# A change to a kernel

A Trainium2 kernel in raw Bass. Each change is traced through the code before it is run; then its result is given, and at the end why.

## The inputs

From the reference program:

~~~python
D_MODEL = 1024
BATCH = 1
SEQ = 512
DEPTH = 1
DEC_BATCH = 8
DEC_SEQ = 4
PAST_LEN = 4096
PAGE_SIZE = 128
GLA_HEADS = 4
GLA_DV = D_MODEL // (2 * GLA_HEADS)
GLA_DK = GLA_DV // 2
GLA_RANK = 16
GLA_TAU = 16.0
GLA_CHUNK = 64
GLA_WIDTH = GLA_HEADS * GLA_DV
NSA_HEADS = 8
NSA_KV_HEADS = 2
NSA_GROUP = NSA_HEADS // NSA_KV_HEADS
NSA_HEAD_DIM = D_MODEL // (2 * NSA_HEADS)
NSA_WIDTH = NSA_HEADS * NSA_HEAD_DIM
CMP_BLK = 32
CMP_STRIDE = 16
CMP_HIDDEN = 2 * NSA_HEAD_DIM
SLC_BLK = 64
SLC_TOP_N = 16
WINDOW = 512
NSA_QBLK = 64
FORCE_BONUS = 1e4
NEG = -1e30
MIX_WIDTH = GLA_WIDTH + NSA_WIDTH
D_FF = -(-8 * D_MODEL // (3 * 256)) * 256
ALPHA = (2 * DEPTH) ** 0.25
BETA = (8 * DEPTH) ** -0.25
KV_W = 2 * NSA_KV_HEADS * NSA_HEAD_DIM
IN_SIZES = (GLA_HEADS * GLA_DK, GLA_HEADS * GLA_DK, GLA_WIDTH, GLA_RANK, GLA_WIDTH,
            NSA_WIDTH, KV_W, KV_W, KV_W, 3 * NSA_HEADS)
IN_WIDTH = sum(IN_SIZES)
IN_SPLITS = tuple(int(v) for v in np.cumsum(IN_SIZES)[:-1])
~~~

The reference program's inputs, by name, type and shape:

~~~text
x_prompt: float32 [1, 512, 1024]
x_sample: float32 [8, 4, 1024]
state_gla: float32 [1, 8, 4, 64, 128]
cache_cmp_kv: float32 [1, 320, 128, 2, 2, 64]
cache_slc_kv: float32 [1, 320, 128, 2, 2, 64]
cache_win_kv: float32 [1, 8, 512, 2, 2, 64]
page_table: int32 [8, 32]
c_prompt: float32 [1, 1024]
c_sample: float32 [8, 1024]
ln_in_g: float32 [1024]
ln_in_b: float32 [1024]
w_ada: float32 [1, 1024, 6144]
b_ada: float32 [1, 6144]
w_in: float32 [1, 1024, 2856]
gla_w_a2: float32 [1, 16, 256]
gla_b_a: float32 [1, 256]
gla_norm_g: float32 [1, 128]
cmp_pe: float32 [1, 32, 2, 64]
cmp_w1: float32 [1, 2, 2048, 128]
cmp_b1: float32 [1, 2, 128]
cmp_w2: float32 [1, 2, 128, 64]
w_o: float32 [1, 1024, 1024]
ln1_g: float32 [1, 1024]
ln1_b: float32 [1, 1024]
w_ffn_in: float32 [1, 1024, 5632]
w_ffn_out: float32 [1, 2816, 1024]
ln2_g: float32 [1, 1024]
ln2_b: float32 [1, 1024]
~~~

## The kernel

This version passes the check below. Parts that the changes do not touch are left out, as marked.

~~~python
from contextlib import ExitStack
import concourse.bass as bass
from concourse import mybir
ALU = mybir.AluOpType
ACT = mybir.ActivationFunctionType
F32 = mybir.dt.float32
I32 = mybir.dt.int32
U32 = mybir.dt.uint32
AX = mybir.AxisListType
P = 128
D = 1024
KD = D // P
LP = 512
TT = LP // P
DB, DS = 8, 4
LS = DB * DS
NT = LP + LS
HALF = NT // 2
NC = 1 + DB
# ... lines 20 to 42 left out
NQ = 32
NG = P // NQ
# ... lines 45 to 57 left out
RING, SLOT = 4, 2 * P * KD
N_ADA1, N_IN, N_ADA3, N_O, N_F1, N_F2 = 8, 12, 4, 4, 22, 16
S_IN = N_ADA1
TURNS = N_IN // RING
S_O = S_IN + 2 * N_IN
S_ADA3 = S_O + N_O
S_F1 = S_ADA3 + N_ADA3
S_F2 = S_F1 + N_F1
def build(nc, a, out):
    (y_t, gla_p, gla_s, cmp_p, cmp_s, slc_p, slc_s, win_p, win_s) = out
    gate_scr = nc.dram_tensor("gate_scr", (LS, R, G, 3), F32, kind="Internal").ap()
    with ExitStack() as ctx:
# ... lines 70 to 72 left out
        def sem(name):
            if name not in sems:
                sems[name] = ctx.enter_context(nc.semaphore(name))
            return sems[name]
# ... lines 77 to 79 left out
        W1 = sb("w1", [P, 2, 2, JP, HID])
        RR = sb("ringreg", [P, RING * SLOT])
        RC = sb("creg", [P, SPAN * KVW])
        RS = sb("sreg", [P, SPAN * KVW + 4 * KVW])
        X = RX[:, :].rearrange("p (k t) -> p k t", k=KD)
        XC = RM[:, :].rearrange("p (k t) -> p k t", k=KD)
        MIXT = XC
        U = RC[:, 0:KD * NT].rearrange("p (k t) -> p k t", k=KD)
        xsum = RC[:, 0:NT]
        SQ = RS[:, 0:KD * NT].rearrange("p (k t) -> p k t", k=KD)
        Z = RZ[:, :].rearrange("p (k t) -> p k t", k=ZT)
        HT = Z
        ring = [RR[:, s * SLOT:(s + 1) * SLOT] for s in range(RING)]
        wslot = [r.rearrange("p (k c) -> p k c", k=KD) for r in ring]
        wslot1 = [r.rearrange("p (k h c) -> p k h c", k=KD, h=2) for r in ring]
        ident = sb("ident", [P, P])
        ones = sb("ones", [P, P])
        pen = sb("pen", [P, P])
        mod = sb("mod", [P, 6, KD, NC])
# ... lines 99 to 104 left out
        rstd = sb("rstd", [P, NT])
# ... lines 106 to 139 left out
        PS = ctx.enter_context(nc.psum_tensor("PS", [P, 8, 512], F32))
        dense = [PS[:, 4 + 2 * b:6 + 2 * b, 0:HALF] for b in range(2)]
        stat = [PS[:, 2 * b:2 * b + 2, 0:HALF] for b in range(2)]
        out_acc = stat + dense
        QW = NT // NG
        rows4 = rstd[:, 0:QW]
        def quarters(t):
            return t.rearrange("p (q t) -> p q t", q=NG)
        def halves(t):
            return t.rearrange("p (h t) -> p h t", h=2)
# ... lines 150 to 201 left out
        KT = RZ[:, 0:SPAN * P]
        KTW = RZ[:, 4096:4096 + WIN]
# ... lines 204 to 224 left out
        QT = KD // 2
        TW = RM[:, :].rearrange("p (n k t) -> p n k t", n=4, k=QT)
        SW = W1[:, :, :, :, :].rearrange("p a b j x -> p (a b j x)").rearrange("p (s n k x) -> p s n k x", s=2, n=4, k=QT)
        SWI = RS[:, 0:2 * 4 * QT * P].rearrange("p (s n k x) -> p s n k x", s=2, n=4, k=QT)
        IB = [[RS[:, 4864 + (4 * s + n) * HALF:4864 + (4 * s + n + 1) * HALF] for n in range(4)] for s in range(2)]
        def pair_banks(n):
            return [2 + 3 * (n % 2) + m for m in range(3)]
        FB = [[RS[:, (9 * s + n) * HALF:(9 * s + n + 1) * HALF] for n in range(5)] for s in range(2)]
        FU, FW = ([RS[:, (9 * s + n) * HALF:(9 * s + n + 2) * HALF] for s in range(2)] for n in (5, 7))
        FT = [RS[:, (18 + 2 * s) * HALF:(20 + 2 * s) * HALF] for s in range(2)]
        ff_banks = ((5, 3, 4), (0, 1, 2))
        NPAIR = ZT // 2
        ISUM = {"u2": 1, "u3": 2, "z22": 3, "z12": 4, "z21": 5}
        FSUM = {"u2": 1, "w1": 2, "u3": 3, "up2": 4, "g2": 5, "up1": 6, "w2": 7}
        def ff_sums(i, k, name):
            return i * 7 * RING + 7 * k + FSUM[name] + 5 * NPAIR
        KH = KF // 2
        LH, WH = KH * HALF, KH * P
# ... lines 243 to 250 left out
        HB = [[HT[:, a * KH:(a + 1) * KH, b * HALF:(b + 1) * HALF] for b in range(2)] for a in range(2)]
        T2 = [x.rearrange("p (k t) -> p k t", k=KH) for x in (RS[:, 22 * HALF:22 * HALF + LH], RM[:, 0:LH])]
        T2 = T2 + [HB[0][1], W1[:, :, :, :, :].rearrange("p a b j x -> p (a b j x)")[:, 0:LH].rearrange("p (k t) -> p k t", k=KH)]
# ... lines 254 to 271 left out
        def matmul(o, lhsT, rhs, start, stop, **kw):
            return nc.tensor.matmul(o, lhsT, rhs, start=start, stop=stop, **kw)
        block = ctx.enter_context(nc.Block())
        @block.sync
        def _(sp):
            for n in range(4):
                sp.dma_start(X[:, 2 * n:2 * n + 2, :], a["x_t"][:, 2 * n:2 * n + 2, :]).then_inc(sem(f"x_in{n}"), 16)
            def stretch(src, base, count, views):
                full = count // RING
                with sp.Fori(0, full) as i:
                    for k in range(RING):
                        sp.wait_ge(sem("weights_used"), i * (2 * RING) + 2 * (base + k - RING + 1))
                        s = (base + k) % RING
                        sp.dma_start(views[s], src[bass.ds(i * RING + k, 1)].rearrange("o p x -> p (o x)")
                                     ).then_inc(sem(f"ring_full{s}"), 16)
                for n in range(base + full * RING, base + count):
                    sp.wait_ge(sem("weights_used"), 2 * (n - RING + 1))
                    sp.dma_start(views[n % RING], src[n - base]).then_inc(sem(f"ring_full{n % RING}"), 16)
            for n in range(RING):
                sp.dma_start(ring[n], a["w_ada"][n]).then_inc(sem(f"ring_full{n}"), 16)
            for n in range(RING, N_ADA1):
                sp.wait_ge(sem("weights_used"), 2 * (n - RING + 1))
                sp.dma_start(ring[n % RING], a["w_ada"][n]).then_inc(sem(f"ring_full{n % RING}"), 16)
# ... lines 295 to 297 left out
                        sp.wait_ge(sem("weights_used"), i * 16 + 2 * (n - RING + 1))
# ... lines 299 to 304 left out
            sp.wait_ge(sem("weights_used"), 2 * (n - RING + 1))
            sp.dma_start(ring[n % RING][:, 0:KD * MISC], a["w_misc"]).then_inc(sem(f"ring_full{n % RING}"), 16)
            sp.wait_ge(sem("weights_used"), 2 * (n - RING + 2))
            sp.dma_start(ring[(n + 1) % RING], a["w_ada"][N_ADA1 + N_IN - 1]).then_inc(sem(f"ring_full{(n + 1) % RING}"), 16)
            sp.wait_ge(sem("weights_used"), 2 * S_O)
# ... lines 310 to 344 left out
            batch(0, False)
            with sp.Fori(1, DB) as b:
# ... lines 347 to 354 stand in the diff
                elif n % RING == 0:
                    sp.wait_ge(sem("weights_used"), 2 * S_F2 + 8 * (n // RING - 1))
# ... lines 357 to 366 left out
        def _(pool):
# ... lines 368 to 421 left out
            nc.gpsimd.memset(rmask[:, LP:NT].rearrange("p (c i) -> p c i", i=DS)[:, :, 0:1], 0.0).then_inc(sem("rmask"), 1)
            us = U[:, :, LP:NT].rearrange("p (a k) (b q) -> p a k b q", a=2, q=DS)
# ... lines 424 to 432 stand in the diff
            pool.wait_ge(sem("ln_var"), 1)
            w = wslot[S_IN % RING].rearrange("p (a k) (h c) -> p a h k c", a=2, h=2)
            pool.wait_ge(sem(f"ring_full{S_IN % RING}"), 16 * (S_IN // RING + 1))
# ... lines 436 to 442 left out
            pool.dma_start(W1[:], a["w1"]).then_inc(sem("w1_in"), 16)
# ... lines 444 to 455 left out
            for lo in range(2):
                rows = slice(lo * DK, (lo + 1) * DK)
# ... lines 458 to 509 left out
            w = wslot1[S_F1 % RING].rearrange("p (a k) h c -> p a h k c", a=2)
            pool.wait_ge(sem(f"ring_full{S_F1 % RING}"), 16 * (S_F1 // RING + 1))
            for n, (o, x, y, op) in enumerate(block_sums([SW[:, 0, m] for m in range(4)], w[:, 0, 0], w[:, 1, 0], w[:, 0, 1], w[:, 1, 1])):
# ... lines 513 to 528 stand in the diff
                        pe.wait_ge(sem(f"x_in{k // 2}"), 16)
                    for h in range(2):
                        last = matmul(stat[0][:, h, :], ones[:, :], X[:, k, h * HALF:(h + 1) * HALF], k == 0, k == KD - 1)
                last.then_inc(sem("ln_mean"), 1)
            def ln_var(nth):
                for k in range(KD):
                    pe.wait_ge(sem("ln_sq"), nth * KD + k + 1)
                    for q in range(NG):
                        last = matmul(PS[q * NQ:(q + 1) * NQ, 2, 0:QW], ones[:, 0:NQ], SQ[:, k, q * QW:(q + 1) * QW], k == 0, k == KD - 1)
                last.then_inc(sem("ln_var"), 1)
            def ln_spread(nth):
# ... lines 540 to 545 stand in the diff
            def slot_ready_in_turn(n, i):
                pe.wait_ge(sem(f"ring_full{n % RING}"), i * 32 + 16 * (n // RING + 1))
            def ada(n, a_, bank, i=0):
                if a_ >= 2 or not isinstance(i, int):
                    pe.wait_ge(sem("ada_row"), i * 4 + a_ - 1)
                for c in range(KD):
                    q = c % NG
                    last = matmul(PS[q * NQ:(q + 1) * NQ, bank + a_ % 2, 0:2 * P], cs[:, c, :], wslot[n % RING][:, c, :],
                                  c < NG, c >= KD - NG)
                last.then_inc(sem("weights_used"), 2)
            def ada_turn(a_, bank):
                k = a_ % 4
                for f in range(2):
                    last = matmul(pmods(bank)[:, 2 * k + f, :], ada_rows[a_ % 2][:, f * P:(f + 1) * P], fold[:, :], True, True)
                last.then_inc(sem("ada_t"), 1)
# ... lines 561 to 577 left out
                    pe.wait_ge(sem("ada_row"), k)
# ... lines 579 to 581 left out
            def product(bank, w, src, start):
                for c in range(QT):
                    last = matmul(PS[:, bank, 0:HALF], w(c), src(c), start and c == 0, c == QT - 1, skip_group_check=not start)
                return last
            def row_turn(a_):
                k = a_ % 4
                pe.wait_ge(sem("ada_row"), a_ + 1)
# ... lines 589 to 593 left out
            def in_pair(n):
                a, b, c = pair_banks(n)
                slot = S_IN + 2 * n
                w = wslot[slot % RING]
                sw = SWI[:, n % 2]
                slot_ready(slot, 0, 0)
                def p2():
                    if n == 0:
                        pe.wait_ge(sem("ln_u"), KD // 2)
                        pe.wait_ge(sem("mod_one"), 3 + KD // 2)
                    pe.wait_ge(sem("blk_copy"), 2 * n + 1)
                    product(a, lambda q: w[:, QT + q, 0:P], lambda q: U[:, QT + q, 0:HALF], False).then_inc(sem("blk_prod"), 1)
# ... lines 606 to 611 left out
                last.then_inc(sem("blk_prod"), 1)
# ... lines 613 to 615 left out
                    pe.wait_ge(sem("blk_s"), 2)
                else:
                    pe.wait_ge(sem("blk_s"), 4 * n + 4)
                if n >= 2:
                    pe.wait_ge(sem("blk_sum"), 5 * (n - 2) + ISUM["z21"])
                product(b, lambda q: sw[:, 1, q, :], lambda q: TW[:, 1, q, :], True).then_inc(sem("blk_prod"), 1)
# ... lines 622 to 624 left out
                    pe.wait_ge(sem("blk_sum"), 5 * (n - 2) + ISUM["z12"])
                product(c, lambda q: sw[:, 0, q, :], lambda q: TW[:, 0, q, :], True).then_inc(sem("blk_prod"), 1)
                if n:
                    p2()
                pe.wait_ge(sem("blk_sum"), 5 * n + ISUM["u2"])
                if n == 0:
                    pe.wait_ge(sem("u_s"), 7)
                    pe.wait_ge(sem("blk_s"), 4)
                product(b, lambda q: sw[:, 2, q, :], lambda q: TW[:, 2, q, :], False).then_inc(sem("blk_prod"), 1)
                pe.wait_ge(sem("blk_copy"), 2 * n + 2)
                if n == 0:
                    pe.wait_ge(sem("u_s"), 8)
                product(c, lambda q: sw[:, 3, q, :], lambda q: U[:, QT + q, HALF:NT], False).then_inc(sem("blk_prod"), 1)
                pe.wait_ge(sem("blk_sum"), 5 * n + ISUM["u3"])
                product(b, lambda q: w[:, QT + q, P:2 * P], lambda q: TW[:, 3, q, :], False).then_inc(sem("weights_used"), 2)
# ... lines 640 to 644 left out
                    pe.wait_ge(sem("blk_sum"), 5 * (NPAIR - 2) + ISUM["z21"])
                    wm = ring[(S_IN + 2 * n) % RING][:, 0:KD * MISC].rearrange("p (k c) -> p k c", k=KD)
                    project(lambda c: wm[:, c, :], 1, U, MISC).then_inc(sem("weights_used"), 2)
# ... lines 648 to 653 left out
                last.then_inc(sem("weights_used"), 2)
            row_turn(N_ADA1 + N_IN - 1)
            pe.wait_ge(sem("dense_free"), NPAIR + 1)
            pe.wait_ge(sem("blk_sum"), 5 * NPAIR)
# ... lines 658 to 973 left out
            with pe.Fori(1, DB - 1) as b:
                batch(b, True, True)
# ... lines 976 to 1015 stand in the diff
                return last
            def ffn_in(i, slots):
                for k in slots:
                    a, b, c = ff_banks[k % 2]
                    w = wslot1[(S_F1 + k) % RING]
                    sw = SW[:, k % 2]
# ... lines 1022 to 1028 stand in the diff
                            last = matmul(PS[:, a, 0:HALF], w[:, q, 0, :], U[:, q, 0:HALF], q == 0, q == QT - 1)
                        last.then_inc(sem("blk_prod"), 1)
                    def p2():
                        if head:
# ... lines 1033 to 1050 stand in the diff
                        pe.wait_ge(sem("blk_s"), 4 * NPAIR + 4)
                    product(b, lambda q: sw[:, 2, q, :], lambda q: TW[:, 2, q, :], False).then_inc(sem("blk_prod"), 1)
                    pe.wait_ge(sem("blk_copy"), 2 * NPAIR + i * 2 * RING + 2 * k + 2)
                    product(c, lambda q: sw[:, 3, q, :], lambda q: U[:, QT + q, HALF:NT], False).then_inc(sem("blk_prod"), 1)
                    pe.wait_ge(sem("blk_sum"), ff_sums(i, k + 2, "u3"))
                    product(b, lambda q: w[:, QT + q, 1, :], lambda q: TW[:, 3, q, :], False).then_inc(sem("weights_used"), 2)
# ... lines 1057 to 1059 left out
                ffn_in(i, range(RING))
            ffn_in(full, range(N_F1 - full * RING))
            def long_product(bank, w, src, start, between=None, at=None):
# ... lines 1063 to 1085 stand in the diff
                def slot(m):
                    pe.wait_ge(*o2_in(n, m))
                def s3():
                    pe.wait_ge(sem("blk_s"), BW2 + 4 if n == 0 else BW2 + 3 + 4 * (n + 1))
                    long_product(d, S2k[3], HB[1][1], True).then_inc(sem("blk_prod"), 1)
# ... lines 1091 to 1095 left out
                    pe.wait_ge(sem("blk_sum"), BS2 + 6 * (n - 1))
                slot(0)
                long_product(a, w[0], HB[0][0], True).then_inc(sem("blk_prod"), 1)
                if n == 0:
                    pe.wait_ge(sem("h_ready"), N_F1)
                def p2(between=None):
                    slot(1)
                    pe.wait_ge(sem("blk_copy"), BC2 + n + 1)
                    long_product(a, w[1], HB[1][0], False, between, 6 if between else None).then_inc(sem("blk_prod"), 1)
                last_pair = n == KD // 2 - 1
# ... lines 1106 to 1117 left out
                if n == 0:
                    pe.wait_ge(sem("blk_s"), BW2 + 6)
                long_product(b, S2k[2], T2[2], False).then_inc(sem("blk_prod"), 1)
# ... lines 1121 to 1138 stand in the diff
            def link(ins):
                step[0] += 1
                ins.then_inc(sem("act_step"), 1)
                act.wait_ge(sem("act_step"), step[0])
            def ln_act(nth):
                for k in range(KD):
                    act.wait_ge(sem("ln_cent"), nth * KD + k + 1)
                    nc.scalar.activation(SQ[:, k, :], XC[:, k, :], ACT.Square).then_inc(sem("ln_sq"), 1)
                act.wait_ge(sem("ln_rec"), nth + 1)
                nc.scalar.activation(rows4, rows4, ACT.Sqrt).then_inc(sem("ln_rstd"), 1)
            def modulated(nth, chunk, tiles):
                for k in tiles:
                    act.wait_ge(sem("ln_h"), nth * KD + k + 1)
                    nc.scalar.activation(U[:, k, 0:LP], X[:, k, 0:LP], ACT.Identity, bias=mod[:, chunk, k, 0:1],
                                         scale=mod[:, chunk + 1, k, 0:1]).then_inc(sem("ln_u"), 1)
            def residual(nth, k):
                nc.scalar.activation(X[:, k, :], X[:, k, :], ACT.Identity, bias=lna[:, 2 * nth + 1, k:k + 1],
                                     scale=lna[:, 2 * nth, k:k + 1]).then_inc(sem("x_alpha"), 1)
# ... lines 1157 to 1163 left out
            for n in range(NPAIR):
                first, _, third = pair_banks(n)
                p1, u2, u3, p5 = IB[n % 2]
# ... lines 1167 to 1189 left out
            for t in range(TT + 1):
# ... lines 1191 to 1193 left out
                bank = 4 - 4 * (t % 2)
# ... lines 1195 to 1282 left out
            def hidden_in(b, c, waited):
# ... lines 1284 to 1286 left out
                nc.scalar.activation(HXS.rearrange("p g (n e) -> p g n e", e=2)[:, :, :, 1], middle(c), ACT.Identity,
                                     bias=cbias[:, c:c + 1]).then_inc(sem("cmp_mid"), 1)
# ... lines 1289 to 1298 left out
            def batch(b, odd, waited, more):
# ... lines 1300 to 1333 left out
                for n in range(9):
                    act.wait_ge(sem("kt_t"), b * 9 + n + 1)
                    dst = KT[:, (n - 1) * 512:n * 512] if n else KTW
# ... lines 1337 to 1345 left out
            with act.Fori(0, DB // 2 - 1) as i:
                batch(i * 2 + 1, 1, True, True)
# ... lines 1348 to 1363 stand in the diff
                    act.wait_ge(sem("blk_sum"), ff_sums(i, k + 2, "g2"))
                    nc.scalar.activation(FT[k % 2][:, HALF:NT], g2, ACT.Tanh, scale=0.5).then_inc(sem("ff_th"), 1)
                    if isinstance(i, int) and i == 0:
# ... lines 1367 to 1373 left out
                gate(i, RING)
            gate(full, N_F1 - full * RING)
# ... lines 1376 to 1400 stand in the diff
            step = [0]
            def link(ins):
                step[0] += 1
                ins.then_inc(sem("dve_step"), 1)
                dve.wait_ge(sem("dve_step"), step[0])
            def ada_row(a_, n, bank, i=0):
                dve.wait_ge(sem("weights_used"), i * 16 + 2 * n + 2)
# ... lines 1408 to 1431 stand in the diff
                nc.vector.scalar_tensor_tensor(out=cth, in0=mod[:, chunk + 1], scalar=1.0, in1=shift, op0=ALU.add, op1=ALU.mult).then_inc(sem("mod_one"), 1)
                nc.vector.scalar_tensor_tensor(out=mod[:, chunk + 1], in0=mod[:, chunk + 1], scalar=1.0, in1=gain, op0=ALU.add, op1=ALU.mult
# ... lines 1434 to 1436 left out
            def mod_copy(i, t, c, bank):
                dve.wait_ge(sem("ada_t"), i * 4 + t)
                nc.vector.tensor_tensor(mod[:, bass.ds(c, 1), :, :].rearrange("p o k c -> p (o k) c"), pmods(bank),
                                        bada[:, bass.ds(c, 1), :].rearrange("p o k -> p (o k)").unsqueeze(2).to_broadcast([P, KD, NC]),
                                        ALU.add).then_inc(sem("mod_free"), 1)
# ... lines 1442 to 1475 left out
            def sums(n, w):
# ... lines 1477 to 1849 left out
            batch(DB - 1, True, False)
            step[0] += SPER * DB
# ... lines 1852 to 1886 stand in the diff
            dve.wait_ge(sem("mod_free"), 7)
            def weight_sums(i, k):
                slot = (S_F1 + k) % RING
# ... lines 1890 to 1894 left out
            def hidden(i, n, more):
                for k in range(n):
                    a, b, c = (PS[:, m, 0:HALF] for m in ff_banks[k % 2])
# ... lines 1898 to 1904 stand in the diff
                    dve.wait_ge(sem("ff_th"), i * 2 * RING + 2 * k + 1)
                    nc.vector.scalar_tensor_tensor(out=gw[:, 0:HALF], in0=th[:, 0:HALF], scalar=1.0, in1=a, op0=ALU.add, op1=ALU.mult
                                                   ).then_inc(sem("blk_sum"), 1)
# ... lines 1908 to 1938 left out
            def residual_half(f, h, part):
                x, ga = X[:, f, :], mod[:, 5, f, :]
                lo, hi = ((0, HALF), (HALF, LP))[h]
                last = nc.vector.scalar_tensor_tensor(out=x[:, lo:hi], in0=part[:, 0:hi - lo], scalar=ga[:, 0:1], in1=x[:, lo:hi],
                                                      op0=ALU.mult, op1=ALU.add)
# ... lines 1944 to 1979 stand in the diff
            for m, (x, y) in ((1, (HB[1][1], T2[0])), (2, (HB[1][1], HB[0][1])), (3, (HB[1][0], T2[1]))):
                nc.vector.tensor_tensor(T2[m], x, y, ALU.subtract).then_inc(sem("blk_s"), 1)
                dve.wait_ge(sem("blk_s"), BW2 + 4 + m)
            for n in range(KD // 2):
                a, b, c, d = (PS[:, m, 0:HALF] for m in o2_banks[n % 2])
                p1 = o2p1[n % 2]
# ... lines 1986 to 1988 left out
                last_pair = n == KD // 2 - 1
# ... lines 1990 to 2004 left out
                if n:
                    dve.wait_ge(sem("blk_prod"), o2_product(n, "s3"))
# ... lines 2007 to 2026 stand in the diff
    import concourse.bacc as bacc
    from concourse import mybir as mb
    from concourse.bass_utils import run_bass_kernel_spmd
    v = {k: np.asarray(x) for k, x in inputs.items()}
    def rows(m):
        return m.reshape(-1, KD, P).transpose(2, 1, 0)
    def tiles(w, per):
# ... lines 2034 to 2079 left out
~~~

## The check

Each version is built for the chip and then run in the instruction-level simulator with its race detector on. The run must end, and the outputs must be finite and agree with the reference within bounds. A version can fail by a data race, a semaphore race, a deadlock, NaN or inf, wrong values, a read of memory that it has not written, or a refusal by the build. The simulator fills memory that was never written with NaN and refuses most reads of bytes that still belong to an earlier tile. The race detector takes semaphore waits and drains, with what follows from them, as order. Queue order serves between TensorE's matmuls and transposes, except in the row-tile case below; on another engine it does not order a compute instruction's write after an earlier compute instruction's read, whatever the distance. It also counts as data races, when nothing orders them, two engines on one PSUM bank and 32-partition quadrant, reads included; two matmuls from different row tiles of one tiling mode into one bank and quadrant; and two Pool instructions in which different Q7 cores both read or both write the same 16 partitions, the cores being counted from each operand's start partition. A wait on an engine's compute instruction covers its earlier compute instructions. Most reads of SBUF or PSUM bytes last written under another tensor's name are refused, padding included.

## Change 1, to the kernel above

~~~diff
--- before.py
+++ after.py
@@ -347,8 +347,22 @@
                 batch(b, True)
             sp.wait_ge(sem("seg_t"), 16 * DB)
             stretch(a["w_o"], S_O, N_O, ring)
-            stretch(a["w_ada"][N_ADA1 + N_IN:], S_ADA3, N_ADA3, ring)
-            stretch(a["w_f1"], S_F1, N_F1, ring)
+            def ada_load(k):
+                slot = (S_ADA3 + k) % RING
+                sp.wait_ge(sem("wo_tile"), KD + 2 * (k + 1))
+                sp.dma_start(ring[slot], a["w_ada"][N_ADA1 + N_IN + k]).then_inc(sem(f"ring_full{slot}"), 16)
+            def ffn_load(k):
+                slot = (S_F1 + k) % RING
+                sp.wait_ge(sem("weights_used"), 2 * (S_F1 + k - RING + 1))
+                sp.dma_start(ring[slot], a["w_f1"][k]).then_inc(sem(f"ring_full{slot}"), 16)
+            ada_load(0)
+            ada_load(1)
+            ffn_load(0)
+            ada_load(2)
+            ada_load(3)
+            for k in range(1, RING):
+                ffn_load(k)
+            stretch(a["w_f1"][RING:], S_F1 + RING, N_F1 - RING, ring)
             for n in range(N_F2):
                 if n < RING:
                     sp.wait_ge(sem("weights_used"), 2 * (S_F2 + n - RING + 1))
@@ -424,9 +438,9 @@
             xs = X[:, :, LP:NT].rearrange("p (a k) (b q) -> p a k b q", a=2, q=DS)
             ms = mod[:, :, :, 1:NC].rearrange("p c (a k) b -> p c a k b", a=2)
             shp = [P, QT, DB, DS]
-            def sample_u(nth, chunk, n):
+            def sample_u(turn, chunk, n):
                 for a_ in range(2):
-                    pool.wait_ge(sem("ln_h"), nth * KD + QT * (a_ + 1))
+                    pool.wait_ge(sem("ln_h"), turn * KD + QT * (a_ + 1))
                     nc.gpsimd.tensor_tensor(us[:, a_], xs[:, a_], ms[:, chunk + 1, a_].unsqueeze(3).to_broadcast(shp), ALU.mult).then_inc(sem("u_s"), 1)
                     pool.wait_ge(sem("u_s"), n + 2 * a_ + 1)
                     nc.gpsimd.tensor_tensor(us[:, a_], us[:, a_], ms[:, chunk, a_].unsqueeze(3).to_broadcast(shp), ALU.add).then_inc(sem("u_s"), 1)
@@ -513,16 +527,11 @@
                 nc.gpsimd.tensor_tensor(o, x, y, op).then_inc(sem("u_s"), 1)
                 pool.wait_ge(sem("u_s"), n + 9)
             pool.wait_ge(sem("mod_one"), 7 + KD // 2)
-            sample_u(1, 3, 12)
+            sample_u(2, 3, 12)
             pool.wait_ge(sem("h_ready"), KH)
             nc.gpsimd.tensor_tensor(T2[0], HB[0][1], HB[0][0], ALU.subtract).then_inc(sem("u_s"), 1)
         @block.tensor
         def _(pe):
-            def sum_mean(nth):
-                pe.wait_ge(sem("x_sum"), (KD + 1) if nth == 1 else 3 * KD + 2)
-                for h in range(2):
-                    last = matmul(stat[0][:, h, :], ones[:, :], xsum[:, h * HALF:(h + 1) * HALF], True, True)
-                last.then_inc(sem("ln_mean"), 1)
             def ln_mean():
                 for k in range(KD):
                     if k % 2 == 0:
@@ -540,6 +549,21 @@
                 pe.wait_ge(sem("ln_rstd"), nth + 1)
                 for q in range(NG):
                     last = matmul(PS[:, q, 0:QW], ones[q * NQ:q * NQ + 1, :], rows4[q * NQ:q * NQ + 1, :], True, True)
+                last.then_inc(sem("ln_bc"), 1)
+            def half_mean(h, turn, bank, sums):
+                pe.wait_ge(sem("x_sum"), sums)
+                matmul(PS[:, bank, 0:HALF], ones[:, :], xsum[:, h * HALF:(h + 1) * HALF], True, True).then_inc(sem("ln_mean"), 1)
+            def half_var(h, turn, bank):
+                for k in range(KD):
+                    pe.wait_ge(sem("ln_sq"), turn * KD + k + 1)
+                    for q in (2 * h, 2 * h + 1):
+                        last = matmul(PS[q * NQ:(q + 1) * NQ, bank, 0:QW], ones[:, 0:NQ], SQ[:, k, q * QW:(q + 1) * QW], k == 0, k == KD - 1)
+                last.then_inc(sem("ln_var"), 1)
+            def half_spread(h, turn, banks):
+                pe.wait_ge(sem("ln_rstd"), turn + 1)
+                for j, bank in enumerate(banks):
+                    q = 2 * h + j
+                    last = matmul(PS[:, bank, 0:QW], ones[q * NQ:q * NQ + 1, :], rows4[q * NQ:q * NQ + 1, :], True, True)
                 last.then_inc(sem("ln_bc"), 1)
             def slot_ready(base, i, k):
                 pe.wait_ge(sem(f"ring_full{(base + k) % RING}"), i * 16 + 16 * ((base + k) // RING + 1))
@@ -976,40 +1000,48 @@
             batch(DB - 1, True, False)
             cmp_values(DB - 1)
             pe.wait_ge(sem("sc_ev"), 4 * DB)
-            slot_ready(S_O, 0, 0)
-            for f in range(2):
+            def wo_tile(n, h):
+                bank = (0, 2, 4, 6)[n % 4] if h == 0 else (3, 2, 5)[n % 3]
+                if n % 2 == 0 and h == 0:
+                    slot_ready(S_O, 0, n // 2)
+                if h == 0 and n >= 4:
+                    pe.wait_ge(sem("res_free"), n - 3)
+                if h == 1:
+                    pe.wait_ge(sem("res_free"), KD + n - 2 if n >= 3 else KD - 2)
                 for c in range(KD):
-                    matmul(out_acc[f][:, 0, :], wslot[S_O % RING][:, c, f * P:(f + 1) * P], MIXT[:, c, 0:HALF], c == 0, c == KD - 1)
+                    last = matmul(PS[:, bank, 0:HALF], wslot[(S_O + n // 2) % RING][:, c, n % 2 * P:(n % 2 + 1) * P],
+                                  MIXT[:, c, h * HALF:(h + 1) * HALF], c == 0, c == KD - 1)
+                last.then_inc(sem("wo_tile"), 1)
+            first = N_ADA1 + N_IN
+            def late_ada(k):
+                slot_ready(S_ADA3 + k, 0, 0)
+                ada(S_ADA3 + k, first + k, 6)
+            def late_turn(k):
+                pe.wait_ge(sem("ada_row"), first + k + 1)
+                ada_turn(first + k, 4)
+            pe.sem_inc(sem("weights_used"), 2 * N_O)
+            for n in range(2):
+                wo_tile(n, 0)
             pe.wait_ge(sem("sc_exp"), 3 * DB)
             pe.wait_ge(sem("vc_ev"), DB)
             tail(DB - 1)
+            wo_tile(2, 0)
             pe.wait_ge(sem("o_rows"), DB)
             turn(DB - 1)
+            for n in range(3, KD):
+                wo_tile(n, 0)
             pe.wait_ge(sem("o_ev"), 2 * DB)
-            for k in range(N_O):
-                slot_ready(S_O, 0, k)
-                for f in range(2):
-                    n = 2 * k + f
-                    pe.wait_ge(sem("res_free"), n + 1)
-                    for c in range(KD):
-                        for h in range(0 if k else 1, 2):
-                            last = matmul(out_acc[n % 4][:, h, :], wslot[(S_O + k) % RING][:, c, f * P:(f + 1) * P],
-                                          MIXT[:, c, h * HALF:(h + 1) * HALF], c == 0, c == KD - 1)
-                    last.then_inc(sem("weights_used"), 1)
-            pe.wait_ge(sem("x_res"), KD)
-            sum_mean(1)
-            first = N_ADA1 + N_IN
-            for k in range(5):
-                if k < 4:
-                    slot_ready(S_ADA3 + k, 0, 0)
-                    ada(S_ADA3 + k, first + k, 6)
-                if k == 1:
-                    ln_var(1)
-                if k >= 1:
-                    pe.wait_ge(sem("ada_row"), first + k)
-                    ada_turn(first + k - 1, 4)
-                if k == 2:
-                    ln_spread(1)
+            for n in range(KD):
+                wo_tile(n, 1)
+                if n == 0:
+                    half_mean(0, 1, 0, 1 + KD)
+                if n == 2:
+                    half_var(0, 1, 1)
+                if n == 4:
+                    late_ada(0)
+                    half_spread(0, 1, (0, 1))
+                if n == 6:
+                    late_ada(1)
             def product(bank, w, src, start):
                 for c in range(QT):
                     last = matmul(PS[:, bank, 0:HALF], w(c), src(c), start and c == 0, c == QT - 1, skip_group_check=not start)
@@ -1022,7 +1054,10 @@
                     head = isinstance(i, int) and i == 0 and k == 0
                     slot_ready(S_F1, i, k)
                     def p1():
-                        pe.wait_ge(sem("blk_sum"), ff_sums(i, k, "w1"))
+                        if head:
+                            pe.wait_ge(sem("res_free"), 2 * KD - 2)
+                        else:
+                            pe.wait_ge(sem("blk_sum"), ff_sums(i, k, "w1"))
                         for q in range(QT):
                             if head:
                                 pe.wait_ge(sem("ln_u"), KD // 2 + q + 1)
@@ -1033,18 +1068,33 @@
                             pe.wait_ge(sem("ln_u"), KD // 2 + KD)
                         pe.wait_ge(sem("blk_copy"), 2 * NPAIR + i * 2 * RING + 2 * k + 1)
                         product(a, lambda q: w[:, QT + q, 0, :], lambda q: U[:, QT + q, 0:HALF], False).then_inc(sem("blk_prod"), 1)
+                    def s0():
+                        pe.wait_ge(sem("blk_sum"), ff_sums(i, k, "g2"))
+                        product(c, lambda q: sw[:, 0, q, :], lambda q: TW[:, 0, q, :], True).then_inc(sem("blk_prod"), 1)
+                    def s1():
+                        pe.wait_ge(sem("blk_sum"), ff_sums(i, k, "up1"))
+                        product(b, lambda q: sw[:, 1, q, :], lambda q: TW[:, 1, q, :], True).then_inc(sem("blk_prod"), 1)
                     p1()
                     if head:
+                        half_mean(1, 2, 0, 1 + 2 * KD)
                         p2()
+                        late_turn(0)
+                        late_turn(1)
+                        late_ada(2)
+                        half_var(1, 2, 1)
+                        late_turn(2)
+                        late_ada(3)
+                        half_spread(1, 2, (0, 1))
+                        late_turn(3)
                         pe.wait_ge(sem("u_s"), 12)
+                        pe.wait_ge(sem("blk_s"), 4 * NPAIR + 1)
+                        s0()
                         pe.wait_ge(sem("blk_s"), 4 * NPAIR + 2)
+                        s1()
                     else:
                         pe.wait_ge(sem("blk_s"), 4 * NPAIR + i * 4 * RING + 4 * k + 4)
-                    pe.wait_ge(sem("blk_sum"), ff_sums(i, k, "up1"))
-                    product(b, lambda q: sw[:, 1, q, :], lambda q: TW[:, 1, q, :], True).then_inc(sem("blk_prod"), 1)
-                    pe.wait_ge(sem("blk_sum"), ff_sums(i, k, "g2"))
-                    product(c, lambda q: sw[:, 0, q, :], lambda q: TW[:, 0, q, :], True).then_inc(sem("blk_prod"), 1)
-                    if not head:
+                        s1()
+                        s0()
                         p2()
                     pe.wait_ge(sem("blk_sum"), ff_sums(i, k + 2, "u2"))
                     if head:
@@ -1063,23 +1113,8 @@
                 for q in range(KH):
                     last = matmul(PS[:, bank, 0:HALF], w[:, q, :], src[:, q, :], start and q == 0, q == KH - 1, skip_group_check=not start)
                     if q == at:
-                        between(1)
+                        between()
                 return last
-            def half_mean(h):
-                pe.wait_ge(sem("x_sum"), 3 * KD + 2 - 2 * h)
-                matmul(PS[:, 3 + h, 0:HALF], ones[:, :], xsum[:, h * HALF:(h + 1) * HALF], True, True).then_inc(sem("ln_mean"), 1)
-            def half_var(h):
-                for k in range(KD):
-                    pe.wait_ge(sem("ln_sq"), (3 - h) * KD + k + 1)
-                    for q in (2 * h, 2 * h + 1):
-                        last = matmul(PS[q * NQ:(q + 1) * NQ, 5 + h, 0:QW], ones[:, 0:NQ], SQ[:, k, q * QW:(q + 1) * QW], k == 0, k == KD - 1)
-                last.then_inc(sem("ln_var"), 1)
-            def half_spread(h):
-                pe.wait_ge(sem("ln_rstd"), 4 - h)
-                for j in range(2):
-                    q = 2 * h + j
-                    last = matmul(PS[:, 6 * h + j, 0:QW], ones[q * NQ:q * NQ + 1, :], rows4[q * NQ:q * NQ + 1, :], True, True)
-                last.then_inc(sem("ln_bc"), 1)
             def ffn_out(n):
                 a, b, c, d = o2_banks[n % 2]
                 w = wpairk[n % 2]
@@ -1121,18 +1156,18 @@
                 if n:
                     s3()
                 if last_pair:
-                    p2(half_mean)
+                    p2(lambda: half_mean(1, 3, 4, 4 * KD))
                 pe.wait_ge(sem("blk_sum"), BS2 + 6 * n + (3 if n else 4))
                 if n == 0:
                     pe.wait_ge(sem("blk_s"), BW2 + 7)
                 slot(3)
-                long_product(b, w[3], T2[3], False, half_var if last_pair else None, 5 if last_pair else None).then_inc(sem("weights_used"), 8)
+                long_product(b, w[3], T2[3], False, (lambda: half_var(1, 3, 6)) if last_pair else None, 5 if last_pair else None).then_inc(sem("weights_used"), 8)
             for n in range(KD // 2):
                 ffn_out(n)
-            half_spread(1)
-            half_mean(0)
-            half_var(0)
-            half_spread(0)
+            half_spread(1, 3, (6, 7))
+            half_mean(0, 4, 3, 4 * KD + 2)
+            half_var(0, 4, 5)
+            half_spread(0, 4, (0, 1))
         @block.scalar
         def _(act):
             step = [0]
@@ -1348,16 +1383,35 @@
                 batch(i * 2 + 2, 0, True, True)
             batch(DB - 1, 1, True, False)
             exponentials_of(DB - 1)
-            ln_act(1)
+            def half_squares(h, turn):
+                t = slice(h * HALF, (h + 1) * HALF)
+                for k in range(KD):
+                    act.wait_ge(sem("ln_cent"), turn * KD + k + 1)
+                    nc.scalar.activation(SQ[:, k, t], XC[:, k, t], ACT.Square).then_inc(sem("ln_sq"), 1)
+            def half_root(h, turn):
+                r = rows4[h * 2 * NQ:(h + 1) * 2 * NQ, :]
+                act.wait_ge(sem("ln_rec"), turn + 1)
+                nc.scalar.activation(r, r, ACT.Sqrt).then_inc(sem("ln_rstd"), 1)
             act.wait_ge(sem("mod_one"), 7 + KD // 2)
-            modulated(1, 3, range(KD))
+            for h in range(2):
+                if h == 1:
+                    act.wait_ge(sem("blk_prod"), 6 * NPAIR + 1)
+                    nc.scalar.activation(FB[0][0], PS[:, ff_banks[0][0], 0:HALF], ACT.Copy).then_inc(sem("blk_copy"), 1)
+                half_squares(h, 1 + h)
+                half_root(h, 1 + h)
+                t = slice(h * HALF, HALF if h == 0 else LP)
+                for k in range(KD):
+                    act.wait_ge(sem("ln_h"), (1 + h) * KD + k + 1)
+                    nc.scalar.activation(U[:, k, t], X[:, k, t], ACT.Identity, bias=mod[:, 3, k, 0:1],
+                                         scale=mod[:, 4, k, 0:1]).then_inc(sem("ln_u"), 1)
             def gate(i, n):
                 for k in range(n):
                     a, b, c = ff_banks[k % 2]
                     p1, u2, u3, p5, g2 = FB[k % 2]
-                    act.wait_ge(sem("blk_prod"), 6 * NPAIR + i * 6 * RING + 6 * k + 1)
-                    nc.scalar.activation(p1, PS[:, a, 0:HALF], ACT.Copy).then_inc(sem("blk_copy"), 1)
-                    act.wait_ge(sem("blk_prod"), 6 * NPAIR + i * 6 * RING + 6 * k + (4 if isinstance(i, int) and i + k == 0 else 3))
+                    if not (isinstance(i, int) and i + k == 0):
+                        act.wait_ge(sem("blk_prod"), 6 * NPAIR + i * 6 * RING + 6 * k + 1)
+                        nc.scalar.activation(p1, PS[:, a, 0:HALF], ACT.Copy).then_inc(sem("blk_copy"), 1)
+                    act.wait_ge(sem("blk_prod"), 6 * NPAIR + i * 6 * RING + 6 * k + 3)
                     nc.scalar.activation(p5, PS[:, c, 0:HALF], ACT.Copy).then_inc(sem("blk_copy"), 1)
                     act.wait_ge(sem("blk_prod"), 6 * NPAIR + i * 6 * RING + 6 * k + 4)
                     nc.scalar.activation(FT[k % 2][:, 0:HALF], PS[:, a, 0:HALF], ACT.Tanh, scale=0.5).then_inc(sem("ff_th"), 1)
@@ -1376,25 +1430,16 @@
             for n in range(KD // 2):
                 act.wait_ge(sem("blk_prod"), o2_product(n, "p1"))
                 nc.scalar.activation(o2p1[n % 2], PS[:, o2_banks[n % 2][0], 0:HALF], ACT.Copy).then_inc(sem("blk_copy"), 1)
-            def half_squares(h):
-                t = slice(h * HALF, (h + 1) * HALF)
-                for k in range(KD):
-                    act.wait_ge(sem("ln_cent"), (3 - h) * KD + k + 1)
-                    nc.scalar.activation(SQ[:, k, t], XC[:, k, t], ACT.Square).then_inc(sem("ln_sq"), 1)
-            def half_root(h):
-                r = rows4[h * 2 * NQ:(h + 1) * 2 * NQ, :]
-                act.wait_ge(sem("ln_rec"), 4 - h)
-                nc.scalar.activation(r, r, ACT.Sqrt).then_inc(sem("ln_rstd"), 1)
             def half_out(h):
                 t = slice(h * HALF, (h + 1) * HALF)
                 for k in range(KD):
-                    act.wait_ge(sem("ln_h"), (3 - h) * KD + k + 1)
+                    act.wait_ge(sem("ln_h"), (4 - h) * KD + k + 1)
                     nc.scalar.activation(X[:, k, t], XC[:, k, t], ACT.Identity, bias=lnv[:, 5, k:k + 1], scale=lnv[:, 4, k:k + 1]).then_inc(sem("ln_x"), 1)
-            half_squares(1)
-            half_root(1)
-            half_squares(0)
+            half_squares(1, 3)
+            half_root(1, 3)
+            half_squares(0, 4)
             half_out(1)
-            half_root(0)
+            half_root(0, 4)
             half_out(0)
         @block.vector
         def _(dve):
@@ -1408,24 +1453,23 @@
                 if a_ >= 2 or not isinstance(i, int):
                     dve.wait_ge(sem("ada_t"), i * 4 + a_ - 1)
                 nc.vector.tensor_copy(ada_rows[a_ % 2], PS[:, bank + a_ % 2, 0:2 * P]).then_inc(sem("ada_row"), 1)
-            def ln_dve(nth, between=None):
-                dve.wait_ge(sem("ln_mean"), nth + 1)
+            def half_centre(h, turn, bank):
+                t = slice(h * HALF, (h + 1) * HALF)
+                dve.wait_ge(sem("ln_mean"), turn + 1)
                 for k in range(KD):
-                    nc.vector.tensor_tensor(halves(XC[:, k, :]), halves(X[:, k, :]), stat[0], ALU.subtract).then_inc(sem("ln_cent"), 1)
-                if between:
-                    between(0)
-                    between(1)
-                dve.wait_ge(sem("ln_var"), nth + 1)
-                link(nc.vector.tensor_scalar(rows4, PS[:, 2, 0:QW], 1e-5, float(D) ** -2, ALU.add, ALU.mult))
-                nc.vector.reciprocal(rows4, rows4).then_inc(sem("ln_rec"), 1)
-                if between:
-                    between(2)
-                dve.wait_ge(sem("ln_bc"), nth + 1)
-                for k in range(KD):
-                    nc.vector.tensor_tensor(quarters((X if nth < 2 else XC)[:, k, :]), quarters(XC[:, k, :]), PS[:, 0:NG, 0:QW], ALU.mult
-                                            ).then_inc(sem("ln_h"), 1)
-                    if between and k == 1:
-                        between(3)
+                    nc.vector.tensor_tensor(XC[:, k, t], X[:, k, t], PS[:, bank, 0:HALF], ALU.subtract).then_inc(sem("ln_cent"), 1)
+            def half_rows(h, turn, bank):
+                rows = slice(h * 2 * NQ, (h + 1) * 2 * NQ)
+                dve.wait_ge(sem("ln_var"), turn + 1)
+                link(nc.vector.tensor_scalar(rows4[rows, :], PS[rows, bank, 0:QW], 1e-5, float(D) ** -2, ALU.add, ALU.mult))
+                nc.vector.reciprocal(rows4[rows, :], rows4[rows, :]).then_inc(sem("ln_rec"), 1)
+            def half_scaled(h, turn, banks, dst, tiles=range(KD)):
+                t = slice(h * HALF, (h + 1) * HALF)
+                dve.wait_ge(sem("ln_bc"), turn + 1)
+                bc = PS[:, banks[0]:banks[1] + 1, 0:QW]
+                for k in tiles:
+                    nc.vector.tensor_tensor(dst[:, k, t].rearrange("p (q t) -> p q t", q=2), XC[:, k, t].rearrange("p (q t) -> p q t", q=2), bc,
+                                            ALU.mult).then_inc(sem("ln_h"), 1)
             def fold_gain(nth, chunk, n):
                 shp = [P, KD, NC]
                 gain, shift = (lnv[:, 2 * nth + m, :].unsqueeze(2).to_broadcast(shp) for m in range(2))
@@ -1852,35 +1896,54 @@
             value_rows(DB - 1)
             tail(DB - 1)
             output(DB - 1)
-            dve.sem_inc(sem("res_free"), 4)
             nc.vector.memset(xsum, 0.0).then_inc(sem("x_sum"), 1)
             dve.wait_ge(sem("x_alpha"), KD)
+            def wo_residual(f, h):
+                lo, hi = ((0, HALF), (HALF, LP))[h]
+                x, ga, n = X[:, f, :], mod[:, 2, f, :], h * KD + f
+                acc = PS[:, (3, 2, 5)[f % 3] if h else (0, 2, 4, 6)[f % 4], 0:HALF]
+                dve.wait_ge(sem("wo_tile"), n + 1)
+                last = nc.vector.scalar_tensor_tensor(out=x[:, lo:hi], in0=acc[:, 0:hi - lo], scalar=ga[:, 0:1], in1=x[:, lo:hi],
+                                                      op0=ALU.mult, op1=ALU.add)
+                if h == 0:
+                    last.then_inc(sem("res_free"), 1)
+                else:
+                    t = rstd[:, 2 * QW:2 * QW + LS]
+                    nc.vector.tensor_tensor(t.rearrange("p (b q) -> p b q", q=DS), acc[:, LP - HALF:HALF].rearrange("p (b q) -> p b q", q=DS),
+                                            ga[:, 1:NC].unsqueeze(2).to_broadcast([P, DB, DS]), ALU.mult).then_inc(sem("res_free"), 1)
+                dve.wait_ge(sem("res_free"), n + 1)
+                if h == 1:
+                    nc.vector.tensor_tensor(x[:, LP:NT], x[:, LP:NT], t, ALU.add).then_inc(sem("x_res"), 1)
+                    dve.wait_ge(sem("x_res"), f + 1)
+                part = slice(h * HALF, (h + 1) * HALF)
+                dve.wait_ge(sem("x_sum"), n + 1)
+                nc.vector.tensor_tensor(xsum[:, part], xsum[:, part], x[:, part], ALU.add).then_inc(sem("x_sum"), 1)
+            def late_row(k):
+                ada_row(N_ADA1 + N_IN + k, S_ADA3 + k, 6)
             for f in range(KD):
-                dve.wait_ge(sem("weights_used"), 2 * S_O + f + 1)
-                if f:
-                    dve.wait_ge(sem("x_res"), f)
-                ga = mod[:, 2, f, :]
-                x = X[:, f, :]
-                for lo, hi in ((0, HALF), (HALF, LP)):
-                    nc.vector.scalar_tensor_tensor(out=x[:, lo:hi], in0=out_acc[f % 4][:, lo // HALF, 0:hi - lo], scalar=ga[:, 0:1], in1=x[:, lo:hi],
-                                                   op0=ALU.mult, op1=ALU.add)
-                t = rstd[:, 0:LS].rearrange("p (b q) -> p b q", q=DS)
-                nc.vector.tensor_tensor(t, out_acc[f % 4][:, 1, LP - HALF:HALF].rearrange("p (b q) -> p b q", q=DS),
-                                        ga[:, 1:NC].unsqueeze(2).to_broadcast([P, DB, DS]), ALU.mult).then_inc(sem("res_free"), 1)
-                dve.wait_ge(sem("res_free"), f + 5)
-                nc.vector.tensor_tensor(x[:, LP:NT], x[:, LP:NT], rstd[:, 0:LS], ALU.add).then_inc(sem("x_res"), 1)
-                dve.wait_ge(sem("x_res"), f + 1)
-                dve.wait_ge(sem("x_sum"), f + 1)
-                nc.vector.tensor_tensor(xsum, xsum, x, ALU.add).then_inc(sem("x_sum"), 1)
-            dve.wait_ge(sem("x_res"), KD)
-            ln_dve(1, lambda k: ada_row(N_ADA1 + N_IN + k, S_ADA3 + k, 6))
+                wo_residual(f, 0)
+            for f in range(KD):
+                wo_residual(f, 1)
+                if f == 0:
+                    half_centre(0, 1, 0)
+                if f == 2:
+                    half_rows(0, 1, 1)
+                if f == 4:
+                    half_scaled(0, 1, (0, 1), X)
+                    late_row(0)
+            late_row(1)
+            half_centre(1, 2, 0)
+            late_row(2)
+            half_rows(1, 2, 1)
+            late_row(3)
+            half_scaled(1, 2, (0, 1), X, range(QT))
+            mod_copy(0, N_ADA1 + N_IN + 4, 5, 4)
+            half_scaled(1, 2, (0, 1), X, range(QT, KD))
             dve.sem_inc(sem("blk_sum"), 14)
             ub = U.rearrange("p (a k) (b t) -> p a b k t", a=2, b=2)
             for n, (o, x, y, op) in enumerate(block_differences([TW[:, m] for m in range(4)], ub[:, 0, 0], ub[:, 0, 1], ub[:, 1, 0], ub[:, 1, 1])):
-                if n == 1:
-                    mod_copy(0, N_ADA1 + N_IN + 4, 5, 4)
                 if n < 2:
-                    dve.wait_ge(sem("ln_u"), KD // 2 + QT * (n + 1))
+                    dve.wait_ge(sem("ln_u"), KD // 2 + KD + QT * (n + 1))
                     dve.wait_ge(sem("u_s"), 14 + 2 * n)
                 nc.vector.tensor_tensor(o, x, y, op).then_inc(sem("blk_s"), 1)
                 dve.wait_ge(sem("blk_s"), 4 * NPAIR + n + 1)
@@ -1898,7 +1961,7 @@
                     p1, u2, u3, p5, g2 = FB[k % 2]
                     up, gw, th = FU[k % 2], FW[k % 2], FT[k % 2]
                     dve.wait_ge(sem("blk_copy"), 2 * NPAIR + i * 2 * RING + 2 * k + 1)
-                    dve.wait_ge(sem("blk_prod"), 6 * NPAIR + i * 6 * RING + 6 * k + (3 if isinstance(i, int) and i + k == 0 else 2))
+                    dve.wait_ge(sem("blk_prod"), 6 * NPAIR + i * 6 * RING + 6 * k + (4 if isinstance(i, int) and i + k == 0 else 2))
                     nc.vector.tensor_tensor(u2, p1, b, ALU.add).then_inc(sem("blk_sum"), 1)
                     if more or k + 1 < n:
                         weight_sums(i, k + 1)
@@ -1944,36 +2007,20 @@
                 if h == 0:
                     last.then_inc(sem("res_free"), 1)
                     adds[1] += 1
-                    dve.wait_ge(sem("res_free"), KD + 4 + adds[1])
+                    dve.wait_ge(sem("res_free"), 2 * KD + adds[1])
                 else:
                     t = rstd[:, 0:LS].rearrange("p (b q) -> p b q", q=DS)
                     nc.vector.tensor_tensor(t, part[:, LP - HALF:HALF].rearrange("p (b q) -> p b q", q=DS),
                                             ga[:, 1:NC].unsqueeze(2).to_broadcast([P, DB, DS]), ALU.mult).then_inc(sem("res_free"), 1)
                     adds[1] += 1
                     adds[2] += 1
-                    dve.wait_ge(sem("res_free"), KD + 4 + adds[1])
+                    dve.wait_ge(sem("res_free"), 2 * KD + adds[1])
                     nc.vector.tensor_tensor(x[:, LP:NT], x[:, LP:NT], rstd[:, 0:LS], ALU.add).then_inc(sem("x_res"), 1)
                     dve.wait_ge(sem("x_res"), KD + adds[2])
                 adds[0] += 1
-                dve.wait_ge(sem("x_sum"), KD + 1 + adds[0])
+                dve.wait_ge(sem("x_sum"), 2 * KD + 1 + adds[0])
                 part_of = slice(h * HALF, (h + 1) * HALF)
                 nc.vector.tensor_tensor(xsum[:, part_of], xsum[:, part_of], x[:, part_of], ALU.add).then_inc(sem("x_sum"), 1)
-            def half_centre(h):
-                t = slice(h * HALF, (h + 1) * HALF)
-                dve.wait_ge(sem("ln_mean"), 4 - h)
-                for k in range(KD):
-                    nc.vector.tensor_tensor(XC[:, k, t], X[:, k, t], PS[:, 3 + h, 0:HALF], ALU.subtract).then_inc(sem("ln_cent"), 1)
-            def half_rows(h):
-                rows = slice(h * 2 * NQ, (h + 1) * 2 * NQ)
-                dve.wait_ge(sem("ln_var"), 4 - h)
-                link(nc.vector.tensor_scalar(rows4[rows, :], PS[rows, 5 + h, 0:QW], 1e-5, float(D) ** -2, ALU.add, ALU.mult))
-                nc.vector.reciprocal(rows4[rows, :], rows4[rows, :]).then_inc(sem("ln_rec"), 1)
-            def half_scaled(h):
-                t = slice(h * HALF, (h + 1) * HALF)
-                dve.wait_ge(sem("ln_bc"), 4 - h)
-                for k in range(KD):
-                    x = XC[:, k, t].rearrange("p (q t) -> p q t", q=2)
-                    nc.vector.tensor_tensor(x, x, PS[:, 6 * h:6 * h + 2, 0:QW], ALU.mult).then_inc(sem("ln_h"), 1)
             adds = [0, 0, 0]
             pair_sums(0)
             dve.wait_ge(sem("u_s"), 17)
@@ -2007,20 +2054,20 @@
                     partial(5, o2t12, o2t12, d)
                     residual_half(2 * n, 1, o2t12)
                 if last_pair:
-                    half_centre(1)
+                    half_centre(1, 3, 4)
                     dve.wait_ge(sem("blk_prod"), o2_product(n, "p2"))
                     residual_half(2 * n, 0, a)
-                    half_rows(1)
+                    half_rows(1, 3, 6)
                 else:
                     pair_sums(n + 1)
                 t21 = o2u2 if last_pair else o2t21
                 dve.wait_ge(sem("weights_used"), 2 * S_F2 + 8 * (n + 1))
                 partial(6, t21, p1, b)
                 residual_half(2 * n + 1, 0, t21)
-            half_centre(0)
-            half_scaled(1)
-            half_rows(0)
-            half_scaled(0)
+            half_centre(0, 4, 3)
+            half_scaled(1, 3, (6, 7), XC)
+            half_rows(0, 4, 5)
+            half_scaled(0, 4, (0, 1), XC)
 _OUTS = [(P, KD, NT), (GH, DK, DV), (DB, GH, DK, DV), (LP, KVW), (LS, KVW), (LP, KVW), (LS, KVW), (LP, KVW), (DB, WIN, KVW)]
 def kernel(**inputs):
     import numpy as np
~~~

### Trace

1. Hunks in order:
 - SP: `ada_load`/`ffn_load` replace two stretches; sems `wo_tile`, `weights_used`, `ring_full`.
 - Pool: `sample_u(2,3,12)`.
 - PE: `sum_mean` goes; `half_mean/var/spread` take turn and bank.
 - PE: `wo_tile` by half, banks 0,2,4,6 then 3,2,5, with LN halves and late adas between.
 - PE ffn head: order p1, p2, s0, s1, late turns between.
 - PE ffn_out: new turns 3, 4.
 - ACT: squares, root and modulation by half; p1's copy moved up.
 - DVE: `ln_dve` goes; `wo_residual`, late rows, half LN; count bases 2*KD.

2. Ring. S_O=32, S_ADA3=36, S_F1=40, all slot 0 mod 4. `ada_load(k)` waits `wo_tile` 10, 12, 14, 16: tiles 2k, 2k+1 of the second half, the last readers of slot k. `pe.sem_inc(sem("weights_used"), 2 * N_O)` lifts 64 to 72; can that release a load early? The w_o loads need 58 to 64, and SP already waited `2 * S_O`. `ffn_load(0)` needs 2*(40-3)=74, which is `late_ada(0)`; `ffn_load(3)` needs 80, the fourth ada. The stretch from 44 starts at 82 = first f1 slot used; 18 loads are four trips plus n=60, 61. Closed.

3. Output banks. First half: tile 4 (bank 0) waits `res_free` 1, tile 7 waits 4. Second half: n=1 takes bank 2, last used by first-half tile 5, and waits `KD - 2`=6, exactly that residual. n=3 (bank 3) waits 9, n=4 (bank 2) 10, n=7 (bank 2) 13: each the prior user. `wo_tile(2, 0)` on bank 4 precedes `turn`, and tile 3 on bank 6 precedes the `o_ev` wait; what `tail` and `turn` use lies in left-out lines, so this stays unresolved.

4. First LN half. `half_mean(0, 1, 0, 1 + KD)` waits `x_sum` 9: memset plus eight adds, so residual 4 has left bank 0. Does centring overwrite MIXT, which XC aliases? It writes columns 0:272 while the remaining tiles read 272:544, and `ln_mean` 2 follows all first-half tiles. `half_var` uses bank 1. `half_spread` rewrites banks 0 and 1 after `ln_rstd`, which follows `ln_rec`, `ln_var`, `ln_sq` and `ln_cent`. Its two row tiles go to different banks. No conflict.

5. rows4 is `rstd[:, 0:136]`; would residual scratch overwrite it mid-LN? The new t is `rstd[:, 272:304]`, disjoint. The next f writes t after `x_res` f+1, so the old read is done.

6. xsum is U[:,0,:]. ACT writes U[:,0,0:272] after `ln_h`, which follows `ln_mean` 2, the reader of that half; DVE then adds only to columns 272:544. The second half is read by `half_mean(1, 2, 0, 17)` before `half_centre(1)` leads to any `ln_h` of turn 2. Closed.

7. Deadlock, DVE against PE. PE: tile 4, `late_ada(0)` (needs load at wo_tile 10), spread 0, tile 5, tile 6 (res 12), `late_ada(1)`, tile 7 (res 13). DVE after f=4: scaled 0, `late_row(0)` (weights 74), then f=5 to 7, `late_row(1)` (76). PE p1 needs `res_free` 14 and `ln_u` 5 to 8, given by ACT's first half. Then half_mean at 17, and p2 needs the p1 copy, which ACT makes at h==1 after `blk_prod` 6*NPAIR+1. `late_turn(0)`, `(1)` need rows 21, 22, both earlier on DVE. `late_row(2)` waits `ada_t` 21 and weights 78; PE supplies both before half_var. half_var needs ACT squares, from centring that DVE did before `late_row(2)`. Turn 2 needs row 23; `late_row(3)` needs 80 and `ada_t` 22; `mod_copy` needs `ada_t` 24 after spread 1. The chain has no cycle.

8. Late banks. Adas use 6 and 7; first-half tiles 3 and 7 left bank 6 by `res_free` 8, and tile 4's wait was 10. Turns use bank 4, whose last tile 6 is counted by res 14. Then s0 writes bank 4 after `mod_copy` reads it: s0 waits `blk_s` 4*NPAIR+1, from a DVE instruction behind `mod_copy`. Bank 3 (tile 6, res 15) is written by s1 after `blk_s` +2, later on DVE. Bank 5 (tile 5, res 14) matches p1's wait.

9. Head order. blk_prod: p1=1, p2=2, s0=3, s1=4. ACT takes p5 at 3; DVE adds b at 4; Tanh at 4 follows p2. blk_sum is 20+14=34, above g2=25 and up1=26. s0 uses TW[0], the first block difference; its operand halves match the n=0 waits: `ln_u` KD//2+KD+4 and `u_s` 14 (a=0 samples). TW[0] covers XC tiles 0 and 1, whose DVE reads are finished because ACT needed `ln_h` for those tiles. Later TW blocks wait for all tiles.

10. RS aliasing: FB[0][0] is SQ[:,0,0:272]. ACT writes it after p1 on PE, which stands behind half_var 0; second-half squares occupy the other columns. u2 and p5 come after s0, hence after half_var 1. Ordered.

11. Closing counts. x_sum: 17 after wo, one more memset implied by the `2 * KD + 1 + adds[0]` wait, 16 adds, total 34; waits 32 and 34 keep the old 24 of 26 relation. res_free base 16, x_res base 8. ln_mean, ln_var, ln_h turns 3 and 4 match on PE, ACT and DVE; banks 4/3, 6/5, (6,7)/(0,1) repeat the old formulas. `between()` now takes none, and the lambdas match.

12. Names. `ln_dve` disappears; whether the first LN on DVE calls it is in lines left out. `ln_act`, `ln_var(nth)` and `ln_spread(nth)` remain. No printed line calls a removed name. half_root and half_rows start at partition 0 or 64 over 64 rows with one PSUM input, which the Trainium skill on PSUM allows.

13. Forecast: no printed line breaks. Remaining risks are bank 4 and 6 before `o_ev`, and the first LN's hidden helper. The riskiest visible access, `mod_copy` sharing bank 4 with s0, is closed by `pe.wait_ge(sem("blk_s"), 4 * NPAIR + 1)`. A pass is expected, with a PSUM race the likeliest miss.

Verdict before the run: it passes the check (chance of passing: 77 in 100).

### Result

The version passed the check. It also gave the right result on a Trainium2 chip.

## Why change 1 passed

A near version deadlocked:

~~~text
DeadlockException: Deadlock detected!
simulate(): machine quiescent with 54 timeline(s) still parked — deadlock:
  core 0 I-260: parked on SemWait { wait: SyncWait { sync_type: semaphore, id: 108, ant_name: Some("weights_used"), wait_mode: sem_ge_imm, wait_value: Some(78), wait_reg: None }, receive_overhead_ns: 0 }
  core 0 I-3792: parked on SemWait { wait: SyncWait { sync_type: semaphore, id: 170, ant_name: Some("blk_copy"), wait_mode: sem_ge_imm, wait_value: Some(23), wait_reg: None }, receive_overhead_ns: 29 }
[cut]
~~~

From that version to this one (the hunks that bear on the fault; 6 others are left out):

~~~diff
--- before.py
+++ after.py
@@ -1395,4 +1395,7 @@
             act.wait_ge(sem("mod_one"), 7 + KD // 2)
             for h in range(2):
+                if h == 1:
+                    act.wait_ge(sem("blk_prod"), 6 * NPAIR + 1)
+                    nc.scalar.activation(FB[0][0], PS[:, ff_banks[0][0], 0:HALF], ACT.Copy).then_inc(sem("blk_copy"), 1)
                 half_squares(h, 1 + h)
                 half_root(h, 1 + h)
@@ -1406,6 +1409,7 @@
                     a, b, c = ff_banks[k % 2]
                     p1, u2, u3, p5, g2 = FB[k % 2]
-                    act.wait_ge(sem("blk_prod"), 6 * NPAIR + i * 6 * RING + 6 * k + 1)
-                    nc.scalar.activation(p1, PS[:, a, 0:HALF], ACT.Copy).then_inc(sem("blk_copy"), 1)
+                    if not (isinstance(i, int) and i + k == 0):
+                        act.wait_ge(sem("blk_prod"), 6 * NPAIR + i * 6 * RING + 6 * k + 1)
+                        nc.scalar.activation(p1, PS[:, a, 0:HALF], ACT.Copy).then_inc(sem("blk_copy"), 1)
                     act.wait_ge(sem("blk_prod"), 6 * NPAIR + i * 6 * RING + 6 * k + 3)
                     nc.scalar.activation(p5, PS[:, c, 0:HALF], ACT.Copy).then_inc(sem("blk_copy"), 1)
~~~

The easiest place to break is the head of the first FFN slot. There `p2` runs before `late_ada(2)` and `half_var(1, 2, 1)` on PE, and it waits `blk_copy` for `2 * NPAIR + 1`. Its copy is placed at `h == 1` in ACT's LN loop: `act.wait_ge(sem("blk_prod"), 6 * NPAIR + 1)`, then the Copy into `FB[0][0]`, before `half_root(1, 2)`.

The near version left that Copy in `gate`, after both LN halves. ACT then waited `ln_rec`, which needs `ln_var` from `half_var`, which stood behind `p2` on PE. `p2` waited for the Copy: a cycle.

The message fits. NPAIR is 11, so `blk_copy` 23 is that wait, likely PE's, since DVE stops at `late_row(2)` before `hidden`. Both `late_row(2)` and SP's `ffn_load(2)` wait `weights_used` 78, which `late_ada(2)` behind `p2` would give; I-260 is likely SP's.

Copying early is safe for memory. `FB[0][0]` is `SQ[:, 0, 0:HALF]`, whose reader `half_var(0, 1, 1)` precedes `p1` on PE, and the check lets a wait on an engine's compute instruction cover its earlier compute instructions. The `gate` guard keeps the Copy from being issued twice. The rule, from the code and message, is that an in-order engine's wait must not depend on later work of its own queue.

The trace in hindsight. The forecast was right. Step 7 decided it, by placing the p1 copy at `h == 1` between PE's `p1` and `p2`; step 10 covered the aliasing of that copy with the squares.

Step 9 is false in "blk_sum is 20+14=34, above g2=25 and up1=26": with NPAIR 11 it is 55+14=69, above 60 and 61. The conclusion stands, since both waits are met. Step 12's "with one PSUM input" holds for `half_rows` alone: `half_root` reads and writes `rows4`, which is in SBUF.

Steps 3 and 12 rested partly on left-out lines: banks used in `tail` and `turn`, and calls of the removed `ln_dve`. The pass settles both for this check, and the chip gave the right result.

To carry over. When a normalization is interleaved with the first products of the next stage, list each engine's queue in order and follow every wait to its producer. Check that the copy a product needs is not queued behind a step that itself waits on work behind that product.
